# A change to a kernel

A Trainium2 kernel in raw Bass. Each change is traced through the code before it is run; then its result is given, and at the end why.

## The inputs

From the reference program:

~~~python
D_MODEL = 1024
BATCH = 1
SEQ = 256
DEPTH = 2
N_MIXERS = 4
GROUP_WIDTH = D_MODEL // N_MIXERS
HEADS = 4
HEAD_DIM = GROUP_WIDTH // HEADS
CONV_WIDTH = 3
SGU_CHUNK = 128
GLA_KEY_DIM = HEAD_DIM // 2
GLA_GATE_RANK = 16
GLA_GATE_NORMALIZER = 16.0
LA_CHUNK = 16
D_FF = 2816
N_EXPERTS = 8
TOP_K = 2
D_FF_EXPERT = 3584
N_MOD = 6
N_DENSE_LAYERS = (DEPTH + 1) // 2
N_MOE_LAYERS = DEPTH // 2
EPS = 1e-6
PROJ_SIZES = (
    GROUP_WIDTH, GROUP_WIDTH, GROUP_WIDTH,
    GROUP_WIDTH, GROUP_WIDTH,
    HEADS * GLA_KEY_DIM, HEADS * GLA_KEY_DIM, GROUP_WIDTH,
    GLA_GATE_RANK, GROUP_WIDTH,
    GROUP_WIDTH, GROUP_WIDTH, GROUP_WIDTH, GROUP_WIDTH,
)
IN_PROJ_WIDTH = sum(PROJ_SIZES)
N_EVEN = (DEPTH + 1) // 2
N_ODD = DEPTH // 2
RMS_EPS = 1e-6
GDN_HEADS = 4
GDN_DK = 128
GDN_DV = 128
GDN_QK_W = GDN_HEADS * GDN_DK
GDN_V_W = GDN_HEADS * GDN_DV
GDN_CONV = 4
GDN_CHUNK = 64
POOL_WINDOWS = (2, 4, 8, 16)
POOL_GROUPS = len(POOL_WINDOWS)
POOL_GROUP_W = 128
ATT_DH = 128
def setup_inputs(seed=0):
    out = dict(first_inputs(seed))
    for name, value in second_inputs(seed + 1).items():
        if name != "x":
            out[name + "_2"] = value
    return out
def setup_inputs(seed=0):
    import zlib
    import numpy as np
    out = dict(_drawn_inputs(seed))
    spreads = {}
    factors = {'norm_mix_g': 2.978,
     'norm_ffn_g': 3.814,
     'final_norm_g': 2.713,
     'sgu_norm_g': 8.0,
     'sgu_b': 8.0,
     'gla_b_gate': 6.918,
     'gla_norm_g': 8.0,
     'hgrn_lower_bounds': 5.284,
     'hgrn_norm_g': 8.0,
     'ada_b_2': 3.76,
     'norm_mix_2': 8.0,
     'norm_ffn_2': 6.972,
     'gdn_norm_2': 8.0,
     'pool_scale_2': 2.834,
     'att_q_norm_2': 8.0,
     'att_k_norm_2': 21.583,
     'ffn_conv_b_2': 26.535}
    for name, (base, spread) in spreads.items():
        noise = np.random.default_rng([zlib.crc32(name.encode()), seed]).standard_normal(out[name].shape)
        drawn = base * np.exp(spread * noise) if base else spread * noise
        out[name] = jnp.asarray(drawn.astype(out[name].dtype))
    for name, factor in factors.items():
        out[name] = (out[name] * factor).astype(out[name].dtype)
    return out
~~~

## The kernel

This version passes the check below. Parts that the changes do not touch are left out, as marked.

~~~python
from contextlib import ExitStack
import concourse.bass as bass
import numpy as np
from concourse import mybir
F32 = mybir.dt.float32
F32R = mybir.dt.float32r
ALU = mybir.AluOpType
ACT = mybir.ActivationFunctionType
AX = mybir.AxisListType.X
P = 128
D = 1024
KD = D // P
T = 256
NT = T // P
EPS = 1e-6
SLOT = 2048
COLS = 256
RING = 6
MODS = 6 * KD
MOD_SLOTS = MODS * P // COLS
MOD_LEAD = 2 * KD * P // COLS
# ... lines 22 to 31 left out
LA = 16
NCH = T // LA
HEADS = 4
ATT_HEADS = 8
# ... lines 36 to 42 stand in the diff
GLOW_COLUMN = 1792
GDN_QKV, GDN_Z, GDN_POOL = 6, 2, 2
PLAN = ("first0", "first1", "even", "odd")
LAYER = {"first0": 0, "first1": 1, "even": 0, "odd": 1}
class Steps:
    def __init__(self, sem, names):
        self.sem, self.names, self.count = sem, names.split(), 0
    def step(self, name):
        assert self.names[self.count % len(self.names)] == name, (name, self.names[self.count % len(self.names)])
        self.count += 1
        return self.sem, 1
    def at(self, name, use):
        return self.sem, use * len(self.names) + self.names.index(name) + 1
# ... lines 56 to 61 left out
def stream_plan(plan):
    at, place = 0, {}
    def put(name, n):
        nonlocal at
        place[name] = at
# ... lines 67 to 83 left out
def constant_columns():
    r = np.arange(P)
    row, col = r[:, None], r[None, :]
    out = {
        "ident": (row == col), "ones": np.ones((P, P)), "half_ones": (row // 64 == col // 64),
# ... lines 89 to 95 stand in the diff
    for qt in range(NT):
        for dil in (1, 4, 16):
# ... lines 98 to 115 left out
    at, out = 0, {}
# ... lines 117 to 120 left out
def build_program(nc, x_in, params_in, consts_in, stream_in, out, plan=PLAN):
    place = stream_plan(plan)
# ... lines 123 to 125 left out
    firsts = [n for n, kind in enumerate(plan) if kind.startswith("first")]
    with ExitStack() as ctx:
        def sb(name, shape):
            return ctx.enter_context(nc.sbuf_tensor(name, shape, F32))
        def sem(name):
            return ctx.enter_context(nc.semaphore(name))
        def steps(name, names):
            return Steps(sem(name), names)
# ... lines 134 to 143 left out
        proj = sb("proj", shapes["proj"])
        ff_hid = sb("ff_hid", shapes["ff_hid"])
        work = sb("work", shapes["work"])
        ring_r, yT_r, ff_hid_r, work_r = (rounded[name] for name in ("ring", "yT", "ff_hid", "work"))
        pflat = proj[:, :, :, :].rearrange("p a b t -> p (a b t)")
# ... lines 149 to 154 stand in the diff
        mod = sb("mod", [P, 4 * MODS])
        cond = sb("cond", [P, 2, KD])
        rstd = sb("rstd", [P, T])
        gain = sb("gain", [P, KD])
        lbs = sb("lbs", [P, 2, 2, 2])
# ... lines 160 to 169 stand in the diff
        def param(name, layer=0, layers=1):
            a, n = param_at[name]
            n //= layers
            return params[:, a + layer * n:a + (layer + 1) * n]
        taken = [0]
        def take(n):
            taken[0] += n
            assert taken[0] <= work_n, taken[0]
            return work[:, taken[0] - n:taken[0]]
        gb = take(T)
        ge = take(4 * T).rearrange("p (a t) -> p a t", a=4)
        gz, gt = ge[:, 0, :], ge[:, 1, :]
        gk = take(2 * T).rearrange("p (a t) -> p a t", a=2)
        gdecay = take(NCH)
        gq = take(4 * T).rearrange("p (h t) -> p h t", h=4)
        gqe = take(4 * T).rearrange("p (h t) -> p h t", h=4)
        hb, hkey = take(2 * T), take(2 * T)
        he = take(4 * 2 * T).rearrange("p (a n) -> p a n", a=4)
# ... lines 188 to 207 stand in the diff
        used = [taken[0]]
        taken[0] = 0
# ... lines 210 to 296 left out
        proj_act = steps("proj_act", "p")
# ... lines 298 to 306 left out
        zero_pool = steps("zero_pool", "zero")
        lb_vec = steps("lb_vec", "max d sum inv lb om")
        lb_act = steps("lb_act", "exp")
        glow_pe = steps("glow_pe", "glow z")
        gla_act = steps("gla_act", "glow t1 ln exps gate")
# ... lines 312 to 322 stand in the diff
        sgu_pe = steps("sgu_pe", "mix")
        conv_vec = steps("conv_vec", "cv c0 c1 c2 y")
# ... lines 325 to 330 left out
        for r, (here, used) in enumerate(((weights_here, weights_used), (again_here, sem("again_used")))):
            passes.append(dict(
                here=here, used=used,
# ... lines 334 to 362 left out
        att_pe = {s: steps(f"att_pe_{s}", s) for s in ("ms", "scores", "turned", "out")}
        att_act = {s: steps(f"att_act_{s}", s) for s in ("sq", "root", "v", "exp", "turned", "out")}
        att_vec = {s: steps(f"att_vec_{s}", s) for s in ("rn", "qk", "logit", "top", "neg", "inv", "prob")}
# ... lines 366 to 398 left out
        proj_before = [sum({"first0": 12, "first1": 12, "even": 10, "odd": 0}[k] for k in plan[:n])
# ... lines 400 to 450 left out
        def _(sp):
# ... lines 452 to 493 left out
        def _(pool):
            def first_mixers(l):
# ... lines 496 to 498 left out
                    pool.wait_ge(params_here, 16)
                if n:
# ... lines 501 to 527 stand in the diff
                for j in range(4):
                    d, lag = poolb[j % 2], 2 ** j
# ... lines 530 to 540 left out
                last.then_inc(*gdn_pool.step("count"))
# ... lines 542 to 572 left out
        def _(act):
# ... lines 574 to 583 left out
            def norm(n, which):
# ... lines 585 to 587 left out
                for k in range(KD):
                    if u:
                        act.wait_ge(*x_ready(u, k))
                    act.activation(hT[:, k, :], xT[:, k, :], ACT.Square).then_inc(*norm_act.step(f"q{k}"))
                act.wait_ge(*norm_pe.at("sum", u))
                act.activation(rstd[:, :], bank(4, 0, T), ACT.Sqrt, bias=EPS, scale=1.0 / D)\
                   .then_inc(*norm_act.step("root"))
# ... lines 595 to 601 left out
            def load_modulation(m, group, blocks=range(MOD_GROUP)):
                act.wait_ge(mod_part, group * MOD_GROUP + (parts_before(m) - MOD_GROUP + blocks[-1] + 1))
                for b in blocks:
# ... lines 605 to 614 stand in the diff
                act.activation(e[:, 0, :], dist[:, 0, :], ACT.Exp, scale=scale)
                act.activation(e[:, 1, :], dist[:, 0, :], ACT.Exp, scale=-scale)
# ... lines 617 to 620 left out
            def first_mixers(l):
# ... lines 622 to 628 stand in the diff
                act.activation(hz, proj[:, HF, :, :].rearrange("p a t -> p (a t)"), ACT.Exp, scale=-1.0)\
                   .then_inc(*hgrn_act.step("e"))
# ... lines 631 to 642 stand in the diff
                last.then_inc(*sgu_act.step("sq"))
# ... lines 644 to 664 stand in the diff
                    last = act.activation(h_tok[:, b // 2, b % 2 * 512:b % 2 * 512 + 512], bank(b), ACT.Copy)
# ... lines 666 to 670 left out
                act.wait_ge(*moe_pe.at("rows", 0))
# ... lines 672 to 676 left out
                last.then_inc(*moe_act.step("rows"))
# ... lines 678 to 742 left out
            def even_mixers(n):
# ... lines 744 to 770 left out
                for m in range(8):
                    last = act.activation(vb[:, m * P:m * P + P], pair[:, m * P:m * P + P], ACT.Copy,
                                          scale=beta[:, m:m + 1])
# ... lines 774 to 913 left out
        def _(pe):
            def mm(o, a, b, start=True, stop=True):
                return pe.matmul(o, lhsT=a, rhs=b, start=start, stop=stop, skip_group_check=True)
# ... lines 917 to 919 left out
            def product(at, to, src, token_major=False, ready=None):
                arrive(at)
                w = slot_k(at)
                for t in range(2):
                    for k in range(KD):
                        if ready and t == 0:
                            ready(k)
                        a, b = w[:, k, t * P:t * P + P], src[:, k, :]
                        if token_major:
# ... lines 929 to 939 stand in the diff
                    mod_done[0] += 1
                    at = place["mod_rest"] + s
                    arrive(at)
                    for t in range(2):
                        for k in range(KD):
                            last = mm(bank(7, 2 * s + t, 2 * s + t + 1), slot_k(at)[:, k, t * P:t * P + P],
                                      cond_of(0)[:, k:k + 1], k == 0, k == KD - 1)
                    last.then_inc(weights_used, 1)
# ... lines 948 to 953 left out
            def norm(n, which):
                u = norms.index((n, which))
                for k in range(KD):
                    pe.wait_ge(*norm_act.at(f"q{k}", u))
                    last = mm(bank(4, 0, T), const("ones"), hT[:, k, :], k == 0, k == KD - 1)
# ... lines 959 to 971 stand in the diff
                        a = (tt * nf + f) * P
# ... lines 973 to 1024 stand in the diff
                    normed(n, 0, k)
# ... lines 1026 to 1035 stand in the diff
                    for vt in range(2):
# ... lines 1037 to 1050 stand in the diff
            def even_mixers(n):
                for tt in range(NT):
# ... lines 1053 to 1174 left out
                def values_of(u):
                    hp, h, qt = u // 4, u // 2 % 2, u % 2
                    pe.wait_ge(*att_act["turned"].at("turned", u))
                    if u % 4 == 0:
                        pe.wait_ge(*att_act["v"].at("v", 3 * hp + 2))
                    if u:
                        pe.wait_ge(*att_act["out"].at("out", u - 1))
                    blocks = ATT_GROUPS * (qt + 1)
                    for b in range(blocks):
                        g, kt = b // (qt + 1), b % (qt + 1)
                        last = mm(bank(3, 0, P), vtok[:, hp % 2, g, kt, h * P:h * P + P], probT[:, u % 2, b, :],
                                  b == 0, b == blocks - 1)
                    last.then_inc(*att_pe["out"].step("out"))
# ... lines 1188 to 1424 left out
        def _(dve):
            def tt(o, a, b, op):
                return dve.tensor_tensor(o, a, b, op)
            def ts(o, a, s1, s2, op0, op1):
                return dve.tensor_scalar(o, a, s1, s2, op0, op1)
            def stt(o, a, s, b, op0, op1):
                return dve.scalar_tensor_tensor(o, a, s, b, op0, op1)
# ... lines 1432 to 1480 left out
            def lower_bounds():
# ... lines 1482 to 1495 left out
                ts(lbs[:, 1, 1, :], lbs[:, 1, 0, :], -1.0, 1.0, ALU.mult, ALU.add).then_inc(*lb_vec.step("om"))
                dve.wait_ge(*lb_vec.at("om", 0))
            def running(vec, l, run, log, dist, w):
# ... lines 1499 to 1501 left out
                c = run.rearrange("p (c i) -> p c i", i=LA)
                d = [dist[:, a, :].rearrange("p (c i) -> p c i", i=LA) for a in range(2)]
# ... lines 1504 to 1540 stand in the diff
                stt(yT[:, a:a + 2, :].rearrange("p a t -> p (a t)"), osq,
                    param("gla_norm_g" if m == "g" else "hgrn_norm_g", LAYER[plan[firsts[l]]], 2), gates[:, 0 if m == "g" else 1, :],
                    ALU.mult, ALU.mult).then_inc(*la_vec.step("y" + m))
            def first_mixers(l):
                n = firsts[l]
                def here(s):
                    dve.wait_ge(*proj_act.at("p", proj_before[n] + s))
                dve.wait_ge(*glow_pe.at("z", l))
                ts(gz, bank(5, 0, T), param("gla_b_gate", LAYER[plan[firsts[l]]], 2), None, ALU.add, ALU.bypass).then_inc(*gla_vec.step("z"))
                dve.wait_ge(*gla_vec.at("z", l))
                stt(gt, gz, -1.0, gz, ALU.mult, ALU.max).then_inc(*gla_vec.step("abs"))
                dve.wait_ge(*hgrn_act.at("e", l))
                ts(hz, hz, 1.0, None, ALU.add, ALU.bypass).then_inc(*hgrn_vec.step("add"))
                dve.wait_ge(*hgrn_vec.at("add", l))
                dve.reciprocal(hz, hz).then_inc(*hgrn_vec.step("sig"))
                dve.wait_ge(*hgrn_vec.at("sig", l))
# ... lines 1557 to 1559 left out
                last.then_inc(*hgrn_vec.step("f"))
                dve.wait_ge(*hgrn_vec.at("f", l))
                ts(hkey, hf, -1.0, 1.0, ALU.mult, ALU.add).then_inc(*hgrn_vec.step("key"))
                dve.wait_ge(*gla_act.at("ln", l))
                stt(gz, gz, 0.0, gt, ALU.min, ALU.subtract).then_inc(*gla_vec.step("min"))
                dve.wait_ge(*gla_vec.at("min", l))
                running(gla_vec, l, gb, gz, gd, T)
                dve.wait_ge(*hgrn_act.at("lnf", l))
                running(hgrn_vec, l, hb, hz, hd, 2 * T)
# ... lines 1569 to 1586 stand in the diff
                dve.tensor_reduce(sgu_s[:, 0:2], proj[:, SV, :, :], AX, ALU.add).then_inc(*sgu_vec.step("sum"))
                dve.wait_ge(*sgu_vec.at("sum", l))
                ts(sgu_s[:, 0:2], sgu_s[:, 0:2], 1.0 / T, None, ALU.mult, ALU.bypass).then_inc(*sgu_vec.step("mu"))
                dve.wait_ge(*sgu_vec.at("mu", l))
                for t in range(NT):
                    last = ts(vn[:, t, :], proj[:, SV, t, :], sgu_s[:, t:t + 1], None, ALU.subtract, ALU.bypass)
                last.then_inc(*sgu_vec.step("d"))
                dve.wait_ge(*sgu_act.at("root", l))
                dve.reciprocal(sgu_s[:, 6:8], sgu_s[:, 4:6]).then_inc(*sgu_vec.step("rs"))
                dve.wait_ge(*sgu_vec.at("rs", l))
                for t in range(NT):
# ... lines 1598 to 1626 stand in the diff
                   .then_inc(*moe_vec.step("copy"))
# ... lines 1628 to 1630 left out
                ts(top, top, -1.0, None, ALU.mult, ALU.bypass).then_inc(*moe_vec.step("neg"))
# ... lines 1632 to 1668 left out
            def experts(r):
# ... lines 1670 to 1701 left out
                def add(e, half):
# ... lines 1703 to 1709 left out
                    def step(i, u, c):
                        g = e * EXPERT_CHUNKS + i * 2 + u
                        two_on = not (isinstance(e, int) and e == EXPERTS - 1 and c in (EXPERT_CHUNKS - 2, EXPERT_CHUNKS - 1))
                        hidden_low(g, u)
                        if two_on:
                            low(0, 3 * u + 5, g + 2)
                        if not is_last(e, c):
                            hidden(g + 1, 1 - u, is_first(e, c) and c == 0)
                        if c == EXPERT_CHUNKS - 2 and not is_last(e):
                            tokens_low(e + 1)
                        if two_on:
                            low(1, 3 * u + 5, g + 2)
                        if not is_last(e, c):
                            low_down(3 * u + (5 if is_last(e, c + 1 if isinstance(c, int) else 0) else 7), g + 1)
                        if c in MOD_SUMS and r == 0 and next_layer < len(plan):
                            mod_parts(next_layer, e, [MOD_SUMS.index(c)])
                        if c in (0, 1) and not is_first(e):
                            add(e - 1, c)
                        if c == 1:
                            if not is_last(e):
                                one_hot(e + 1)
                            stt(put_back, spot_row[:, bass.ds(e, 1), :].rearrange("p a t -> p (a t)"),
                                partition, comb_row[:, bass.ds(e, 1), :].rearrange("p a t -> p (a t)"),
                                ALU.is_equal, ALU.mult).then_inc(m["backs"], 1)
# ... lines 1734 to 1997 left out
    place = stream_plan(plan)
# ... lines 1999 to 2008 left out
        at = place[f"in{n}"]
# ... lines 2010 to 2027 left out
        at = place[f"ffn{n}"]
# ... lines 2029 to 2056 left out
    both = range(2)
# ... lines 2058 to 2081 left out
    return np.ascontiguousarray(np.concatenate([out[k] for k in PARAM_COLUMNS], 1))
# ... lines 2083 to 2101 left out
~~~

## The check

Each version is built for the chip and then run in the instruction-level simulator with its race detector on. The run must end, and the outputs must be finite and agree with the reference within bounds. A version can fail by a data race, a semaphore race, a deadlock, NaN or inf, wrong values, a read of memory that it has not written, or a refusal by the build. The simulator fills memory that was never written with NaN and refuses most reads of bytes that still belong to an earlier tile. The race detector takes semaphore waits and drains, with what follows from them, as order. Queue order serves between TensorE's matmuls and transposes, except in the row-tile case below; on another engine it does not order a compute instruction's write after an earlier compute instruction's read, whatever the distance. It also counts as data races, when nothing orders them, two engines on one PSUM bank and 32-partition quadrant, reads included; two matmuls from different row tiles of one tiling mode into one bank and quadrant; and two Pool instructions in which different Q7 cores both read or both write the same 16 partitions, the cores being counted from each operand's start partition. A wait on an engine's compute instruction covers its earlier compute instructions. Most reads of SBUF or PSUM bytes last written under another tensor's name are refused, padding included.

## Change 1, to the kernel above

~~~diff
--- before.py
+++ after.py
@@ -36,7 +36,7 @@
 ATT_GROUPS = 3
 LEVELS = 7
 NEG = -1e30
-HF, HQ, HI, AQK, AV, SV, SU, CC, CX, CB, HG, AR = range(12)
+HF, HQ, HI, AQK, AV, SV, HG, AR, CC, CX, CB, SU = range(12)
 TOKEN_MAJOR = (HI, AV, SV)
 COLUMN_OF = {HF: 2320, HQ: 2064, HI: 2576, AQK: 1280, AV: 1536, SV: 1024, SU: 768, CC: 256, CX: 512, CB: 0,
              HG: 2832, AR: 1808}
@@ -89,7 +89,7 @@
         "upto": (row <= col), "before": (row < col),
         "same_chunk": (row // LA == col // LA) & (row <= col),
         "restart": np.tile((np.arange(2 * T) % LA != 0), (P, 1)),
-        "chunk_of": (row // LA == np.arange(P // LA)[None, :]),
+        "parity": (row // LA % 2 == np.arange(2)[None, :]),
         "levels": np.concatenate([((col >> l) & 1 == 1) & (row >> l == (col >> l) - 1) for l in range(LEVELS)], 1),
     }
     rel = []
@@ -149,6 +149,7 @@
         pflat_r = rounded["proj"][:, :, :, :].rearrange("p a b t -> p (a b t)")
         hT = sb("hT", shapes["hT"])
         xT = sb("xT", [P, KD, T])
+        h_heads = sb("h_heads", [P, NT * 4 * P + 5 * T])
         consts = sb("consts", [P, const_n])
         params = sb("params", [P, param_n])
         flag = ctx.enter_context(nc.sbuf_tensor("flag", [P, 1], mybir.dt.int32))
@@ -160,10 +161,14 @@
         lbw = sb("lbw", [P, 5, 2])
         ff_silu = sb("ff_silu", [P, 4, T])
         ff_mid = sb("ff_mid", [P, 4, T])
-        banks = [ctx.enter_context(nc.psum_tensor(f"bank{i}", [P, 512], F32)) for i in range(6)]
+        banks = {i: ctx.enter_context(nc.psum_tensor(f"bank{i}", [P, 512], F32)) for i in (0, 1, 4, 5)}
+        mid = ctx.enter_context(nc.psum_tensor("bank23", [P, 1024], F32))
         pair = ctx.enter_context(nc.psum_tensor("bank67", [P, 1024], F32))
         def bank(i, a=0, b=512):
-            return banks[i][:, a:b] if i < 6 else pair[:, 512 * (i - 6) + a:512 * (i - 6) + b]
+            if i in banks:
+                return banks[i][:, a:b]
+            two, half = (mid, i - 2) if i < 4 else (pair, i - 6)
+            return two[:, 512 * half + a:512 * half + b]
         def const(name):
             a, n = const_at[name]
             return consts[:, a:a + n]
@@ -188,20 +193,23 @@
         hz, hf = he[:, 0, :], he[:, 1, :]
         hk = take(4 * T).rearrange("p (a n) -> p a n", a=2)
         hdecay = take(2 * NCH)
-        hq = take(4 * T).rearrange("p (f h t) -> p f h t", f=2, h=2)
-        hqe = take(4 * T).rearrange("p (f h t) -> p f h t", f=2, h=2)
-        v_chunks = hT[:, :, :].rearrange("p k t -> p (k t)")
-        state = take(NCH * T)
-        hd = state[:, 0:4 * T].rearrange("p (a n) -> p a n", a=2)
-        gd = state[:, 4 * T:6 * T].rearrange("p (a t) -> p a t", a=2)
-        ku_tok = take(2 * T)
-        glow = ku_tok[:, 0:T]
+        hq, hqe = take(2 * T), take(2 * T)
+        h_state = take(2 * NCH * 64)
+        hd = h_state[:, 0:4 * T].rearrange("p (a n) -> p a n", a=2)
+        gd = h_state[:, 4 * T:6 * T].rearrange("p (a t) -> p a t", a=2)
+        h_state = h_state.rearrange("p (f c v) -> p f c v", f=2, c=NCH)
+        g_state = take(NCH * 64).rearrange("p (c v) -> p c v", c=NCH)
+        g_values, h_values = (take(NT * 2 * T).rearrange("p (t a v) -> p t a v", t=NT, a=2) for _ in range(2))
+        gku_tok, hku_tok = h_heads[:, NT * 4 * P + 4 * T:], take(2 * T)
+        glow = hku_tok[:, 0:T]
+        h_scores = h_heads[:, 0:NT * 4 * P].rearrange("p (t n) -> p t n", t=NT)
+        h_osq, h_orn = (h_heads[:, NT * 4 * P + a * 2 * T:NT * 4 * P + (a + 1) * 2 * T] for a in range(2))
         sgu_w = take(4 * P).rearrange("p (h t) -> p h t", h=HEADS)
         sgu_s = take(8)
-        scores = ff_silu[:, :, :].rearrange("p a t -> p (a t)").rearrange("p (t n) -> p t n", t=NT)
+        g_scores = ff_silu[:, :, :].rearrange("p a t -> p (a t)").rearrange("p (t n) -> p t n", t=NT)
         gates = ff_mid[:, :, :].rearrange("p a t -> p (a t)").rearrange("p (m n) -> p m n", m=2)
-        osq = ff_hid[:, 0:2, :].rearrange("p a t -> p (a t)")
-        orn = ff_hid[:, 2:4, :].rearrange("p a t -> p (a t)")
+        g_osq = ff_hid[:, 0:2, :].rearrange("p a t -> p (a t)")
+        g_orn = ff_hid[:, 2:4, :].rearrange("p a t -> p (a t)")
         vn = take(2 * T).rearrange("p (t d) -> p t d", t=NT)
         cv = take(2 * T).rearrange("p (f t) -> p f t", f=2)
         cacc = take(2 * T).rearrange("p (f t) -> p f t", f=2)
@@ -312,11 +320,13 @@
         gla_vec = steps("gla_vec", "z abs min run dist ku")
         hgrn_act = steps("hgrn_act", "e lnf exps gate")
         hgrn_vec = steps("hgrn_vec", "add sig f key run dist ku")
-        v_pool = steps("v_pool", "vg0 vg1 vh0 vh1")
-        la_pe = steps("la_pe", " ".join(f"{n}{m}" for m in "gh" for n in ("tr", "sa", "sb", "u0", "u1", "o", "ms")))
-        la_act = steps("la_act", " ".join(f"{n}{m}" for m in "gh" for n in ("ku", "osq", "root")))
-        la_vec = steps("la_vec", " ".join(f"{n}{m}" for m in "gh" for n in (
-            ["sa", "sb"] + [f"st{c}" for c in range(1, NCH)] + ["rn", "on", "y"])))
+        v_pool = steps("v_pool", "vh vg")
+        la_pe = steps("la_pe", "trg sag sbg trh sah sbh og oh msg msh")
+        la_act = steps("la_act", "kug kuh osqg osqh rootg rooth")
+        la_row = steps("la_row", " ".join(f"{m}{q}" for m in ("g", "h0", "h1") for q in range(8)))
+        la_vec = steps("la_vec", "sag sbg sah sbh " +
+                       " ".join(f"st{m}{c}" for m in ("g", "h0", "h1") for c in range(1, NCH)) +
+                       " rng ong yg rnh onh yh")
         sgu_pool = steps("sgu_pool", "w")
         sgu_act = steps("sgu_act", "sq root")
         sgu_vec = steps("sgu_vec", "sum mu d rs vn mix y")
@@ -501,27 +511,18 @@
                     pool.wait_ge(*mod_rest.at("m", n))
                 else:
                     pool.wait_ge(mod_part, KD)
-                for buf in (gq, gqe, hq, hqe):
-                    last = pool.memset(buf, 0.0)
-                last.then_inc(*zero_pool.step("zero"))
+                pool.memset(gq, 0.0)
+                pool.memset(gqe, 0.0).then_inc(*zero_pool.step("zero"))
                 pool.tensor_tensor(sgu_w, param("sgu_w", LAYER[plan[firsts[l]]], 2).rearrange("p (h t) -> p h t", h=HEADS),
                                    const("upto").unsqueeze(1).to_broadcast([P, HEADS, P]), ALU.mult)\
                     .then_inc(*sgu_pool.step("w"))
-                for m, slot in (("g", AV), ("h", HI)):
-                    if m == "g":
-                        pool.wait_ge(*proj_act.at("p", proj_before[n] + 11))
+                for m, slot, values in (("h", HI, h_values), ("g", AV, g_values)):
+                    pool.wait_ge(*proj_act.at("p", proj_before[n] + slot))
                     for tt in range(NT):
-                        if m == "g" and tt == 0:
-                            pass
-                        elif tt == 1:
-                            pool.wait_ge(*la_pe.at("u0" + m, l))
-                        else:
-                            pool.wait_ge(*la_pe.at("u1g", l))
-                        pool.tensor_tensor(
-                            v_chunks.rearrange("p (c v) -> p c v", c=8),
-                            proj[:, slot, tt, :].unsqueeze(1).to_broadcast([P, 8, T]),
-                            const("chunk_of").unsqueeze(2).to_broadcast([P, 8, T]), ALU.mult)\
-                            .then_inc(*v_pool.step(f"v{m}{tt}"))
+                        last = pool.tensor_tensor(values[:, tt, :, :],
+                                                  proj[:, slot, tt, :].unsqueeze(1).to_broadcast([P, 2, T]),
+                                                  const("parity").unsqueeze(2).to_broadcast([P, 2, T]), ALU.mult)
+                    last.then_inc(*v_pool.step("v" + m))
             def even_mixers(n):
                 pool.wait_ge(*proj_act.at("p", proj_before[n] + 9))
                 src = poolx
@@ -605,10 +606,10 @@
                     act.dma_start(mod_ring[:, b, :],
                                   stream_in[bass.ds(group * MOD_GROUP + (place[f"mod{m}"] + b), 1)]
                                   .rearrange("a p n -> p (a n)")).then_inc(mod_here[b], 16)
-            def evacuate(n, slots):
+            def evacuate(n, slots, places=4):
                 for s in slots:
                     act.wait_ge(weights_used, place[f"in{n}"] + s + 1)
-                    act.activation(proj[:, s, :, :], bank(s % 4).rearrange("p (a t) -> p a t", a=2), ACT.Copy)\
+                    act.activation(proj[:, s, :, :], bank(s % places).rearrange("p (a t) -> p a t", a=2), ACT.Copy)\
                        .then_inc(*proj_act.step("p"))
             def exps(l, steps_act, steps_vec, decay, dist, run, e, scale):
                 act.wait_ge(*steps_vec.at("dist", l))
@@ -622,7 +623,7 @@
                 n = firsts[l]
                 act.wait_ge(*glow_pe.at("glow", l))
                 act.activation(glow[0:16, :], bank(4, 0, T)[0:16, :], ACT.Copy).then_inc(*gla_act.step("glow"))
-                evacuate(n, [HF])
+                evacuate(n, [HF], 2)
                 act.wait_ge(*gla_vec.at("abs", l))
                 act.activation(gt, gt, ACT.Exp, scale=-1.0).then_inc(*gla_act.step("t1"))
                 act.wait_ge(*proj_act.at("p", proj_before[n] + HF))
@@ -631,12 +632,12 @@
                 act.wait_ge(*gla_act.at("t1", l))
                 act.activation(gt, gt, ACT.Ln, bias=1.0).then_inc(*gla_act.step("ln"))
                 exps(l, gla_act, gla_vec, gdecay, gd, gb, ge, 1.0 / 16.0)
-                evacuate(n, [HQ])
+                evacuate(n, [HQ], 2)
                 act.wait_ge(*hgrn_vec.at("key", l))
                 act.activation(hz, hf, ACT.Ln).then_inc(*hgrn_act.step("lnf"))
-                evacuate(n, [HI, AQK])
+                evacuate(n, [HI, AQK], 2)
                 exps(l, hgrn_act, hgrn_vec, hdecay, hd, hb, he, 1.0)
-                evacuate(n, [AV, SV])
+                evacuate(n, [AV, SV], 2)
                 act.wait_ge(*sgu_vec.at("d", l))
                 for tt in range(NT):
                     last = act.activation(cacc[:, tt, :], vn[:, tt, :], ACT.Square, accum_out=sgu_s[:, 2 + tt:3 + tt])
@@ -644,21 +645,29 @@
                 act.wait_ge(*sgu_act.at("sq", l))
                 act.activation(sgu_s[:, 4:6], sgu_s[:, 2:4], ACT.Sqrt, bias=EPS, scale=1.0 / T)\
                    .then_inc(*sgu_act.step("root"))
-                evacuate(n, [SU, CC, CX, CB, HG, AR])
+                act.wait_ge(*la_pe.at("trg", l))
+                act.activation(gku_tok, bank(5, 0, T), ACT.Copy).then_inc(*la_act.step("kug"))
+                evacuate(n, [HG], 2)
+                act.wait_ge(*la_pe.at("trh", l))
+                act.activation(hku_tok, bank(5), ACT.Copy).then_inc(*la_act.step("kuh"))
+                evacuate(n, [AR], 2)
                 act.wait_ge(*proj_act.at("p", proj_before[n] + AR))
                 act.activation(gates[:, 0, :], proj[:, AR, :, :].rearrange("p a t -> p (a t)"), ACT.Silu)\
                    .then_inc(*gla_act.step("gate"))
                 act.activation(gates[:, 1, :], proj[:, HG, :, :].rearrange("p a t -> p (a t)"), ACT.Silu)\
                    .then_inc(*hgrn_act.step("gate"))
-                for m in "gh":
-                    w = 2 * P if m == "g" else 4 * P
-                    act.wait_ge(*la_pe.at("tr" + m, l))
-                    act.activation(ku_tok[:, 0:w], bank(5, 0, w), ACT.Copy).then_inc(*la_act.step("ku" + m))
-                    act.wait_ge(*la_pe.at("o" + m, l))
-                    act.activation(osq, bank(5), ACT.Square).then_inc(*la_act.step("osq" + m))
-                    act.wait_ge(*la_pe.at("ms" + m, l))
-                    act.activation(orn, bank(4), ACT.Sqrt, bias=EPS, scale=1.0 / 64)\
-                       .then_inc(*la_act.step("root" + m))
+                evacuate(n, [CC], 2)
+                act.wait_ge(*la_pe.at("og", l))
+                act.activation(g_osq, bank(5), ACT.Square).then_inc(*la_act.step("osqg"))
+                evacuate(n, [CX], 2)
+                act.wait_ge(*la_pe.at("oh", l))
+                act.activation(h_osq, bank(6), ACT.Square).then_inc(*la_act.step("osqh"))
+                act.wait_ge(*la_pe.at("msg", l))
+                act.activation(g_orn, bank(4), ACT.Sqrt, bias=EPS, scale=1.0 / 64).then_inc(*la_act.step("rootg"))
+                evacuate(n, [CB], 2)
+                act.wait_ge(*la_pe.at("msh", l))
+                act.activation(h_orn, bank(4), ACT.Sqrt, bias=EPS, scale=1.0 / 64).then_inc(*la_act.step("rooth"))
+                evacuate(n, [SU], 2)
             def router(n):
                 act.wait_ge(*moe_pe.at("turned", 0))
                 for b in range(4):
@@ -929,11 +938,11 @@
                             a, b = src[:, k, t * P:t * P + P], w[:, k, :]
                         last = mm(to[:, t * T:t * T + T], a, b, k == 0, k == KD - 1)
                 last.then_inc(weights_used, 1)
-            def project(n, slots, token_major=()):
+            def project(n, slots, token_major=(), places=4):
                 for s in slots:
-                    if s >= 4:
-                        pe.wait_ge(*proj_act.at("p", proj_before[n] + s - 4))
-                    product(place[f"in{n}"] + s, bank(s % 4), hT, s in token_major)
+                    if s >= places:
+                        pe.wait_ge(*proj_act.at("p", proj_before[n] + s - places))
+                    product(place[f"in{n}"] + s, bank(s % places), hT, s in token_major)
             def modulate(count):
                 for _ in range(min(count, MOD_SLOTS - MOD_LEAD - mod_done[0])):
                     s = mod_done[0]
@@ -959,13 +968,11 @@
                 last.then_inc(*norm_pe.step("sum"))
             def normed(n, which, k):
                 pe.wait_ge(*shift_act.at(f"h{k}", 2 * n + which))
-            def la(l, m, between):
-                n = firsts[l]
-                key, q, qe = (gk, gq, gqe) if m == "g" else (hk, hq, hqe)
-                slot = AV if m == "g" else HI
-                pe.wait_ge(*(gla_vec if m == "g" else hgrn_vec).at("ku", l))
+            def turn_keys(l, m):
+                key, last_of = (gk, gla_vec) if m == "g" else (hk, hgrn_vec)
+                pe.wait_ge(*last_of.at("ku", l))
                 if m == "h":
-                    pe.wait_ge(*la_vec.at("ong", l))
+                    pe.wait_ge(*la_act.at("kug", l))
                 nf = 1 if m == "g" else 2
                 for tt in range(NT):
                     for f in range(nf):
@@ -973,52 +980,81 @@
                         last = pe.transpose(bank(5, a, a + P), key[:, 1, f * T + tt * P:f * T + tt * P + P],
                                             const("ident"))
                 last.then_inc(*la_pe.step("tr" + m))
-                for tt, b in ((0, 4), (1, 6)):
-                    if tt == 1 and m == "g":
-                        pe.wait_ge(*sgu_vec.at("mix", l))
-                    if m == "g":
-                        last = mm(bank(b).rearrange("p (h t) -> p h t", h=4), key[:, 0, tt * P:tt * P + P],
-                                  q[:, :, tt * P:tt * P + P])
-                    else:
-                        for f in range(2):
-                            last = mm(bank(b, f * T, f * T + T).rearrange("p (h t) -> p h t", h=2),
-                                      key[:, 0, f * T + tt * P:f * T + tt * P + P], q[:, f, :, tt * P:tt * P + P])
-                    last.then_inc(*la_pe.step(("sa", "sb")[tt] + m))
-                pe.wait_ge(*la_act.at("ku" + m, l))
+            def within_chunks(l, m):
                 if m == "g":
-                    pe.wait_ge(*proj_act.at("p", proj_before[n] + 11))
-                for tt in range(NT):
-                    pe.wait_ge(*v_pool.at(f"v{m}{tt}", l))
-                    if tt == 1:
-                        pe.wait_ge(*la_vec.at("st8" + m, l))
-                    for b in range(4):
-                        if m == "g":
-                            last = mm(bank(b), ku_tok[:, tt * P:tt * P + P], v_chunks[:, b * 512:b * 512 + 512])
-                        else:
-                            f, half = b // 2, b % 2
-                            v = v_chunks.rearrange("p (c v) -> p c v", c=8)[:, 4 * half:4 * half + 4, f * P:f * P + P]
-                            last = mm(bank(b).rearrange("p (c v) -> p c v", c=4),
-                                      ku_tok[:, (tt * 2 + f) * P:(tt * 2 + f) * P + P], v)
-                    last.then_inc(*la_pe.step(f"u{tt}" + m))
-                    between()
-                pe.wait_ge(*la_vec.at("st15" + m, l))
-                st = state.rearrange("p (c v) -> p c v", c=NCH)
+                    for tt, b in ((0, 4), (1, 6)):
+                        mm(bank(b).rearrange("p (h t) -> p h t", h=4), gk[:, 0, tt * P:tt * P + P],
+                           gq[:, :, tt * P:tt * P + P]).then_inc(*la_pe.step(("sa", "sb")[tt] + m))
+                    return
+                for half, b in ((0, 4), (1, 6)):
+                    step, r = ("sa", "sb")[half], slice(64 * half, 64 * half + 64)
+                    pe.wait_ge(*la_vec.at(step + "g", l))
+                    for f in range(2):
+                        for tt in range(NT):
+                            a, c = (f * NT + tt) * P, slice(f * T + tt * P, f * T + tt * P + P)
+                            last = mm(bank(b, a, a + P), hk[r, 0, c], hq[r, c])
+                    last.then_inc(*la_pe.step(step + m))
+            def updates(l, m, to_head, keys_of, values_of):
+                for q in range(8):
+                    tt, j = divmod(q, 4)
+                    r, a = slice(32 * j, 32 * j + 32), (j % 2 * 8 + tt * 4 + j // 2 * 2) * 64
+                    if q >= 2:
+                        pe.wait_ge(*la_row.at(f"{m}{q - 2}", l))
+                    for h, rows in to_head:
+                        last = mm(mid[rows, a:a + 2 * 64].rearrange("p (a v) -> p a v", a=2),
+                                  keys_of(r, tt, h), values_of(r, tt, h))
+                    last.then_inc(*la_row.step(f"{m}{q}"))
+            def g_updates(l):
+                pe.wait_ge(*la_act.at("kug", l))
+                pe.wait_ge(*v_pool.at("vg", l))
+                pe.wait_ge(*sgu_vec.at("mix", l))
+                updates(l, "g", [(h, slice(32 * h, 32 * h + 32)) for h in range(HEADS)],
+                        lambda r, tt, h: gku_tok[r, tt * P + 32 * h:tt * P + 32 * h + 32],
+                        lambda r, tt, h: g_values[r, tt, :, 64 * h:64 * h + 64])
+            def h_updates(l, f):
+                if f == 0:
+                    pe.wait_ge(*la_act.at("kuh", l))
+                    pe.wait_ge(*v_pool.at("vh", l))
+                    pe.wait_ge(*la_vec.at(f"stg{NCH - 1}", l))
+                else:
+                    pe.wait_ge(*la_vec.at(f"sth0{NCH - 1}", l))
+                updates(l, f"h{f}", [(half, slice(64 * half, 64 * half + 64)) for half in range(2)],
+                        lambda r, tt, half: hku_tok[r, (tt * 2 + f) * P + 64 * half:(tt * 2 + f) * P + 64 * half + 64],
+                        lambda r, tt, half: h_values[r, tt, :, f * P + 64 * half:f * P + 64 * half + 64])
+            def read_out(l, m):
+                if m == "g":
+                    b, slot, scores = 5, AV, g_scores
+                    pe.wait_ge(*la_act.at("kuh", l))
+                    pe.wait_ge(*la_vec.at(f"stg{NCH - 1}", l))
+                else:
+                    b, slot, scores = 6, HI, h_scores
+                    pe.wait_ge(*la_vec.at(f"sth1{NCH - 1}", l))
                 for half in range(2):
+                    rows = slice(64 * half, 64 * half + 64)
                     for vt in range(2):
                         h = 2 * vt + half
                         for tt in range(NT):
                             a = vt * T + tt * P
-                            mm(bank(5, a, a + P)[64 * half:64 * half + 64, :], proj[:, slot, tt, h * 64:h * 64 + 64],
+                            mm(bank(b, a, a + P)[rows, :], proj[:, slot, tt, h * 64:h * 64 + 64],
                                scores[:, tt, h * P:h * P + P], vt == 0 and tt == 0, False)
-                        for c in range(1, NCH):
-                            a = vt * T + c * LA
-                            rq = qe[:, h, c * LA:c * LA + LA] if m == "g" else qe[:, vt, half, c * LA:c * LA + LA]
-                            last = mm(bank(5, a, a + LA)[64 * half:64 * half + 64, :], st[:, c, h * 64:h * 64 + 64],
-                                      rq, False, c == NCH - 1)
+                    for c in range(1, NCH):
+                        t = slice(c * LA, c * LA + LA)
+                        if m == "g":
+                            last = mm(bank(b).rearrange("p (a t) -> p a t", a=2)[rows, :, t], g_state[:, c - 1, :],
+                                      gqe[:, half:HEADS:2, t], False, c == NCH - 1)
+                            continue
+                        for f in range(2):
+                            a = f * T + c * LA
+                            last = mm(bank(b, a, a + LA)[rows, :], h_state[rows, f, c - 1, :], hqe[rows, a:a + LA],
+                                      False, c == NCH - 1)
                 last.then_inc(*la_pe.step("o" + m))
-                between()
+            def head_squares(l, m):
                 pe.wait_ge(*la_act.at("osq" + m, l))
-                mm(bank(4), const("half_ones"), osq).then_inc(*la_pe.step("ms" + m))
+                if m == "g":
+                    pe.wait_ge(*la_vec.at("sah", l))
+                else:
+                    pe.wait_ge(*la_act.at("rootg", l))
+                mm(bank(4), const("half_ones"), g_osq if m == "g" else h_osq).then_inc(*la_pe.step("ms" + m))
             def first_mixers(l):
                 n = firsts[l]
                 for k in range(KD):
@@ -1026,10 +1062,13 @@
                     last = mm(bank(4, 0, T)[0:16, :], param("w_glow", LAYER[plan[firsts[l]]], 2)[:, k * 16:k * 16 + 16], hT[:, k, :],
                               k == 0, k == KD - 1)
                 last.then_inc(*glow_pe.step("glow"))
-                project(n, [0], TOKEN_MAJOR)
+                project(n, [0], TOKEN_MAJOR, 2)
                 pe.wait_ge(*gla_act.at("glow", l))
                 mm(bank(5, 0, T), param("gla_w_gate", LAYER[plan[firsts[l]]], 2)[0:16, :], glow[0:16, :]).then_inc(*glow_pe.step("z"))
-                project(n, range(1, 12), TOKEN_MAJOR)
+                project(n, range(1, 6), TOKEN_MAJOR, 2)
+                turn_keys(l, "g")
+                within_chunks(l, "g")
+                project(n, [6], TOKEN_MAJOR, 2)
                 pe.wait_ge(*sgu_vec.at("vn", l))
                 pe.wait_ge(*sgu_pool.at("w", l))
                 for half in range(2):
@@ -1037,14 +1076,25 @@
                         h = 2 * vt + half
                         for tt in range(NT):
                             a = vt * T + tt * P
-                            last = mm(bank(6, a, a + P)[64 * half:64 * half + 64, :], vn[:, tt, h * 64:h * 64 + 64],
+                            last = mm(bank(2, a, a + P)[64 * half:64 * half + 64, :], vn[:, tt, h * 64:h * 64 + 64],
                                       sgu_w[:, h, :])
                 last.then_inc(*sgu_pe.step("mix"))
-                count = 0 if n else 1
-                modulate(count * 2)
-                la(l, "g", lambda: modulate(count * 2))
-                modulate(count * 2)
-                la(l, "h", lambda: modulate(count * 2))
+                turn_keys(l, "h")
+                within_chunks(l, "h")
+                g_updates(l)
+                project(n, [7], TOKEN_MAJOR, 2)
+                h_updates(l, 0)
+                project(n, [8], TOKEN_MAJOR, 2)
+                read_out(l, "g")
+                h_updates(l, 1)
+                project(n, [9], TOKEN_MAJOR, 2)
+                read_out(l, "h")
+                head_squares(l, "g")
+                project(n, [10], TOKEN_MAJOR, 2)
+                head_squares(l, "h")
+                project(n, [11], TOKEN_MAJOR, 2)
+                if n == 0:
+                    modulate(MOD_SLOTS - MOD_LEAD)
                 pe.wait_ge(*conv_vec.at("y", l))
                 pe.wait_ge(*sgu_vec.at("y", l))
                 pe.wait_ge(*la_vec.at("yh", l))
@@ -1504,37 +1554,38 @@
                 shape = [P, w // LA, LA]
                 tt(d[0], c, c[:, :, LA // 2:LA // 2 + 1].to_broadcast(shape), ALU.subtract)
                 tt(d[1], c[:, :, LA - 1:LA].to_broadcast(shape), c, ALU.subtract).then_inc(*vec.step("dist"))
-            def la(l, m):
-                n = firsts[l]
+            def mask_scores(l, m):
                 mask = const("same_chunk").unsqueeze(1).to_broadcast([P, HEADS, P])
-                for t, b in ((0, 4), (1, 6)):
-                    s = ("sa", "sb")[t] + m
-                    dve.wait_ge(*la_pe.at(s, l))
-                    tt(scores[:, t, :].rearrange("p (h t) -> p h t", h=4), bank(b).rearrange("p (h t) -> p h t", h=4),
-                       mask, ALU.mult).then_inc(*la_vec.step(s))
-                st = state.rearrange("p (c v) -> p c v", c=NCH)
+                for u, b in ((0, 4), (1, 6)):
+                    step = ("sa", "sb")[u] + m
+                    dve.wait_ge(*la_pe.at(step, l))
+                    if m == "g":
+                        o, a = g_scores[:, u, :].rearrange("p (h t) -> p h t", h=4), bank(b).rearrange("p (h t) -> p h t", h=4)
+                        last = tt(o, a, mask, ALU.mult)
+                    else:
+                        a = bank(b).rearrange("p (f t n) -> p f t n", f=2, t=NT)
+                        o = h_scores.rearrange("p t (f h n) -> p f t h n", f=2, h=2)[:, :, :, u, :]
+                        for f in range(2):
+                            last = tt(o[:, f], a[:, f], mask[:, 0:NT, :], ALU.mult)
+                    last.then_inc(*la_vec.step(step))
+            def states(l, m, state, decay):
+                dve.wait_ge(*la_row.at(f"{m}7", l))
                 for c in range(1, NCH):
-                    t, cc = divmod(c - 1, 8)
-                    if cc == 0:
-                        dve.wait_ge(*la_pe.at(f"u{t}" + m, l))
-                    if c > 1:
-                        dve.wait_ge(*la_vec.at(f"st{c - 1}" + m, l))
-                    for f in range(1 if m == "g" else 2):
-                        if m == "g":
-                            part, cols = bank(cc // 2, cc % 2 * T, cc % 2 * T + T), slice(0, T)
-                            decay = gdecay[:, c - 1:c]
-                        else:
-                            part = bank(f * 2 + cc // 4, cc % 4 * P, cc % 4 * P + P)
-                            cols, decay = slice(f * P, f * P + P), hdecay[:, f * NCH + c - 1:f * NCH + c]
-                        if c == 1:
-                            last = dve.tensor_copy(st[:, c, cols], part)
-                        else:
-                            last = stt(st[:, c, cols], st[:, c - 1, cols], decay, part, ALU.mult, ALU.add)
-                    last.then_inc(*la_vec.step(f"st{c}" + m))
+                    tt_, j, odd = (c - 1) // 8, (c - 1) // 2 % 4, (c - 1) % 2
+                    a = (j % 2 * 8 + tt_ * 4 + j // 2 * 2 + odd) * 64
+                    update = mid[:, a:a + 64]
+                    if c == 1:
+                        last = dve.tensor_copy(state[:, 0, :], update)
+                    else:
+                        dve.wait_ge(*la_vec.at(f"st{m}{c - 1}", l))
+                        last = stt(state[:, c - 1, :], state[:, c - 2, :], decay[:, c - 1:c], update, ALU.mult, ALU.add)
+                    last.then_inc(*la_vec.step(f"st{m}{c}"))
+            def normed_heads(l, m):
+                osq, orn, b = (g_osq, g_orn, 5) if m == "g" else (h_osq, h_orn, 6)
                 dve.wait_ge(*la_act.at("root" + m, l))
                 dve.reciprocal(orn, orn).then_inc(*la_vec.step("rn" + m))
                 dve.wait_ge(*la_vec.at("rn" + m, l))
-                tt(osq, bank(5), orn, ALU.mult).then_inc(*la_vec.step("on" + m))
+                tt(osq, bank(b), orn, ALU.mult).then_inc(*la_vec.step("on" + m))
                 dve.wait_ge(*la_vec.at("on" + m, l))
                 dve.wait_ge(*(gla_act if m == "g" else hgrn_act).at("gate", l))
                 a = 4 if m == "g" else 6
@@ -1569,18 +1620,16 @@
                 dve.wait_ge(*zero_pool.at("zero", l))
                 here(AQK)
                 dve.wait_ge(*gla_act.at("exps", l))
+                scale = float(32 ** -0.5)
                 for h in range(4):
                     r = slice(32 * h, 32 * h + 32)
                     for buf, e in ((gq, 0), (gqe, 3)):
-                        stt(buf[r, h, :], proj[r, AQK, 0, :], float(32 ** -0.5), ge[r, e, :], ALU.mult, ALU.mult)
+                        stt(buf[r, h, :], proj[r, AQK, 0, :], scale, ge[r, e, :], ALU.mult, ALU.mult)
                 tt(gk[:, 0, :], proj[:, AQK, 1, :], ge[:, 1, :], ALU.mult)
                 tt(gk[:, 1, :], proj[:, AQK, 1, :], ge[:, 2, :], ALU.mult).then_inc(*gla_vec.step("ku"))
                 dve.wait_ge(*hgrn_act.at("exps", l))
-                for f in range(2):
-                    for h in range(2):
-                        r = slice(64 * h, 64 * h + 64)
-                        for buf, e in ((hq, 0), (hqe, 3)):
-                            tt(buf[r, f, h, :], proj[r, HQ, f, :], he[r, e, f * T:f * T + T], ALU.mult)
+                for buf, e in ((hq, 0), (hqe, 3)):
+                    tt(buf, proj[:, HQ, :, :].rearrange("p a t -> p (a t)"), he[:, e, :], ALU.mult)
                 tt(hk[:, 0, :], hkey, he[:, 1, :], ALU.mult)
                 tt(hk[:, 1, :], hkey, he[:, 2, :], ALU.mult).then_inc(*hgrn_vec.step("ku"))
                 here(SV)
@@ -1598,29 +1647,36 @@
                     last = stt(vn[:, t, :], vn[:, t, :], sgu_s[:, 6 + t:7 + t], param("sgu_norm_g", LAYER[plan[firsts[l]]], 2),
                                ALU.mult, ALU.mult)
                 last.then_inc(*sgu_vec.step("vn"))
-                here(CB)
-                tt(cv, proj[:, CC, :, :], proj[:, CX, :, :], ALU.mult).then_inc(*conv_vec.step("cv"))
+                mask_scores(l, "g")
+                dve.wait_ge(*sgu_pe.at("mix", l))
+                bias = param("sgu_b", LAYER[plan[firsts[l]]], 2).rearrange("p (v t) -> p v t", v=2).unsqueeze(2).to_broadcast([P, 2, 2, P])
+                tt(cv.rearrange("p v (t i) -> p v t i", t=2), bank(2).rearrange("p (v t i) -> p v t i", v=2, t=2),
+                   bias, ALU.add).then_inc(*sgu_vec.step("mix"))
+                mask_scores(l, "h")
+                states(l, "g", g_state, gdecay)
+                for f in range(2):
+                    states(l, f"h{f}", h_state[:, f, :, :], hdecay[:, f * NCH:f * NCH + NCH])
+                here(CX)
+                tt(vn, proj[:, CC, :, :], proj[:, CX, :, :], ALU.mult).then_inc(*conv_vec.step("cv"))
                 dve.wait_ge(*conv_vec.at("cv", l))
                 w = param("conv_w", LAYER[plan[firsts[l]]], 2).rearrange("p (f k) -> p f k", f=2)
                 for f in range(2):
-                    last = ts(cacc[:, f, :], cv[:, f, :], w[:, f, 2:3], None, ALU.mult, ALU.bypass)
+                    last = ts(cacc[:, f, :], vn[:, f, :], w[:, f, 2:3], None, ALU.mult, ALU.bypass)
                 last.then_inc(*conv_vec.step("c0"))
                 for back in (1, 2):
                     dve.wait_ge(*conv_vec.at(f"c{back - 1}", l))
                     for f in range(2):
-                        last = stt(cacc[:, f, back:T], cv[:, f, 0:T - back], w[:, f, 2 - back:3 - back],
+                        last = stt(cacc[:, f, back:T], vn[:, f, 0:T - back], w[:, f, 2 - back:3 - back],
                                    cacc[:, f, back:T], ALU.mult, ALU.add)
                     last.then_inc(*conv_vec.step(f"c{back}"))
+                normed_heads(l, "g")
+                here(CB)
                 dve.wait_ge(*conv_vec.at("c2", l))
                 tt(yT[:, 0:2, :], cacc, proj[:, CB, :, :], ALU.mult).then_inc(*conv_vec.step("y"))
-                dve.wait_ge(*sgu_pe.at("mix", l))
-                bias = param("sgu_b", LAYER[plan[firsts[l]]], 2).rearrange("p (v t) -> p v t", v=2).unsqueeze(2).to_broadcast([P, 2, 2, P])
-                tt(cv.rearrange("p v (t i) -> p v t i", t=2), bank(6).rearrange("p (v t i) -> p v t i", v=2, t=2),
-                   bias, ALU.add).then_inc(*sgu_vec.step("mix"))
+                normed_heads(l, "h")
+                here(SU)
                 dve.wait_ge(*sgu_vec.at("mix", l))
                 tt(yT[:, 2:4, :], cv, proj[:, SU, :, :], ALU.mult).then_inc(*sgu_vec.step("y"))
-                la(l, "g")
-                la(l, "h")
             def router(n):
                 dve.wait_ge(*moe_pe.at("logits", 0))
                 dve.tensor_copy(logits, bank(4, 0, 16).rearrange("p (t e) -> p t e", t=NT))\
~~~

### Trace

1. Hunks in order.
- Slot renumbering: HG=6, AR=7, CC=8, CX=9, CB=10, SU=11.
- Constant `parity` (2 columns) replaces `chunk_of` (8).
- New SBUF tensor `h_heads` [128, 2304].
- PSUM: banks 0, 1, 4, 5 stay single; `mid` holds 2–3 and `pair` 6–7.
- Work views: packed `hq`/`hqe`, separate states, values, scores and squares.
- Step lists `v_pool`, `la_pe`, `la_act`, `la_row`, `la_vec`.
- Pool: fewer memsets, parity values.
- ACT: two-bank evacuation, reordered copies and roots.
- PE: two-bank projection, `turn_keys`, `within_chunks`, `updates`, `read_out`, `head_squares`, one late `modulate`.
- DVE: `mask_scores`, `states`, `normed_heads`, packed `hq`, reordered SGU and conv.

2. Space. The removed takes are 2048 (`hq`, `hqe`) + 4096 + 512 = 6656 floats. The new ones are 1024 + 2048 + 1024 + 2048 + 512 = 6656. The `taken[0] <= work_n` assertion therefore sees the same number. `h_heads` adds 9216 bytes per partition; the total cannot be formed from what is printed. PSUM is 4 + 2 + 2 = 8 banks.

3. Views of `h_heads`: scores 0:1024, `h_osq` 1024:1536, `h_orn` 1536:2048, `gku_tok` 2048:2304. These are disjoint, and 256 columns is what `bank(5, 0, T)` supplies.

4. Do the step names match issue order? PE issues trg, sag, sbg, trh, sah, sbh, og, oh, msg, msh, as listed. ACT issues kug, kuh, osqg, osqh, rootg, rooth. DVE issues the four masks, stg1–15, sth01–15, sth11–15, then rn/on/y for g and h. Pool issues vh, vg. `la_row` is g0–7, h00–07, h10–17. The assertions in `step` hold.

5. Slots. ACT evacuates 0, 1, 2, 3, 4, 5, 6, 7, 8, 9, 10, 11 in that order, so each `at("p", proj_before[n] + s)` names the right count. PE slot s waits on s−2 and uses bank s%2: slot 2 waits on 0, slot 7 on 5, slot 11 on 9. The stream builder for the column order is left out; `COLUMN_OF` is keyed by slot.

6. Deadlock, first half? PE projects 1–5; slot 5 needs AQK evacuated. ACT reaches that after the gla `exps`, which needs the DVE distances; DVE runs `running(gla_vec...)` before waiting on `lnf`. ACT then needs sgu `d`, which DVE gives after `here(SV)`. PE's `trg` needs gla `ku`, earlier on DVE. ACT takes `trg`, copies kug and evacuates HG. PE's mix needs `vn`, which needs only the sgu root.

7. Deadlock, second half? PE trh needs kug; sah needs DVE sag; g_updates needs DVE mix. None of these depends on slot 7. Slot 7 then frees ACT's AR, and h_updates(0) needs kuh and stg15. Slot 8, then og, lets ACT pass `osqg`. h_updates(1) needs sth015, slot 9 needs AR, and oh needs sth115. msg needs osqg and DVE sah; slot 10 needs CC; msh needs osqh and rootg. ACT issues rootg before CB and waits on msh only after it. DVE asks for CX, rootg, CB, rooth, SU in ACT's order. No cycle appears.

8. Row tiles in `updates`. q=0: j=0, a=0, bank 2. q=1: j=1, a=512, bank 3. q=2: j=2, a=128, bank 2, after `la_row` q0. q=4: j=0, tt=1, a=256, after q2. q=7: j=3, a=896, ending at 1024, after q5. Two row tiles therefore never write one bank unordered. Within one q only the column tile changes. Across groups, h0 waits on stg15 and h1 on sth015, and g waits on sgu mix for bank 2.

9. Do these updates land where DVE reads? For c=1, a=0 (j=0, even). For c=8: tt=0, j=3, odd, a=(8+2+1)*64=704, the second half of q3's output at 640. For c=15: tt_=1, j=3, even, a=896. This agrees. `parity` zeroes the other 16-row chunk of the 32 rows. Head mapping: g rows 32h with values 64h; h rows 64·half with values f·128+64·half, which is head 2f+half. The recurrence uses decay c−1, as the removed one did.

10. `within_chunks` h: half 0 contracts rows 0–63 into bank 4 and half 1 rows 64–127 into bank 6, so the row tiles use different banks. `pe.wait_ge(*la_vec.at(step + "g", l))` covers DVE's reads of g scores. The mask output is regrouped to f, t, h with h=u, matching `scores[:, tt, h * P:...]` with h=2·vt+half.

11. `read_out` accumulation. The first matmul of each half sets start, clearing bank bits on its own two quadrants (the Trainium skill's PSUM page gives bank × written quadrants as the zero region). Other intra products find clear bits and overwrite; chunk products add. For g, `gqe` is zero outside rows 32h, so a K=128 product with `g_state` picks one head; `half:HEADS:2` gives heads half and half+2. For h, halves differ in row tile but also in output quadrants, 0–63 against 64–127.

12. Is the K=64 product at rows 64–127 after a K=128 product in the same quadrants of bank 6 unordered? The full-height product occupies all four row groups, so the two overlap in the array and are not distinct row tiles of one mode; queue order serves. This is the least certain access.

13. PSUM sharing. Bank 5: z is read before gla `ku`; kug precedes trh (`la_act.at("kug")`); kuh precedes og; osqg precedes DVE's ong through rootg. Bank 6: DVE sbh precedes oh through sth115; ACT's osqh precedes DVE's onh through rooth. Bank 4: sah precedes msg, and rootg precedes msh. Bank 2: mix is read before g_updates. Bank 7 takes only `modulate`: formerly 2+6+2+6=16 slots, now 24−8=16.

14. SBUF reuse. `h_state` covers `hd` and `gd`; DVE writes it after both `exps` waits. `glow` lies in `hku_tok`, rewritten by ACT after trh, which follows PE's glow product. `vn` is rewritten by conv after the sgu mix wait. `cacc` is rewritten after the root wait. `hT` is no longer overwritten by Pool, so late projections read it intact. Both value buffers are complete before `v_pool`, which PE waits for. State indices 0–14 are written and read; 15 is neither.

15. Engines and alignment: Pool reads and writes only SBUF; new operand partitions start at 0, 32, 64 or 96. Earlier users of bank 6 and of the work bytes from the preceding layer are partly left out; the first write of bank 6 now comes behind the wait on gla `ku`.

16. Weighing: no printed line fails. The riskiest access is the row-tiled `updates` into banks 2 and 3, closed by `pe.wait_ge(*la_row.at(f"{m}{q - 2}", l))`. Residual risk lies in the mixed-height accumulation of bank 6, the SBUF total and unseen lines. The forecast is a pass.

Verdict before the run: it passes the check (chance of passing: 77 in 100).

### Result

The version passed the check. It also gave the right result on a Trainium2 chip.

## Why change 1 passed

A near version failed with a data race:

~~~text
PsumBankConflict: PSUM bank conflict (core 0): PE WRITE(bank23) and the earlier DVE READ(bank23) both use PSUM bank 4, partitions 0-31, and nothing orders them: the earlier instruction is DVE instruction #71 and engine PE is only synchronized with DVE instructions through #66.
Prior Instruction I-10688 : DVE TensorCopy wait:S[la_row]>=1 out=[dt.float32@work_set+11056:[[16888, 128], [1, 64]]] in=[dt.float32@bank23_set:[[1024, 128], [1, 64]]]  update:S[la_vec]++1
[cut]
~~~

From that version to this one:

~~~diff
--- before.py
+++ after.py
@@ -1570,7 +1570,7 @@
                     last.then_inc(*la_vec.step(step))
             def states(l, m, state, decay):
+                dve.wait_ge(*la_row.at(f"{m}7", l))
                 for c in range(1, NCH):
                     tt_, j, odd = (c - 1) // 8, (c - 1) // 2 % 4, (c - 1) % 2
-                    dve.wait_ge(*la_row.at(f"{m}{tt_ * 4 + j}", l))
                     a = (j % 2 * 8 + tt_ * 4 + j // 2 * 2 + odd) * 64
                     update = mid[:, a:a + 64]
~~~

The weakest place is `mid`, which PE fills and DVE reads. In `updates`, q0, q2, q4 and q6 of every group write the first half of `mid`, at columns 0, 128, 256 and 384. `pe.wait_ge(*la_row.at(f"{m}{q - 2}", l))` orders those PE writes among themselves but waits on no DVE read.

`dve.wait_ge(*la_row.at(f"{m}7", l))` before the loop in `states` keeps DVE out until all eight updates are done. In the other direction, `h_updates` waits for `stg15`, then `sth015`, before refilling `mid`.

The near version waited per state for `tt_ * 4 + j`. Its c=1 TensorCopy carries `wait:S[la_row]>=1`, g0 alone, and reads columns 0–63. PE was synchronized with DVE only through #66, while the copy is #71. The PE write is not named; likely it is g2, which needs only g0. The columns differ, but the bank and partitions 0–31 are shared. "PSUM bank 4" is the first half of `mid`, allocated after four single banks.

The deciding rule is in the message and on the Trainium skill's PSUM page: two engines may not access one bank and quadrant at once, reads included, whatever the columns.

The trace in hindsight. The verdict came from steps 7, 8 and 13, but the DVE read of `mid` against PE's later updates of the same group was never tested; step 8 tested it only across groups. Step 16's "closed by" `la_row.at(f"{m}{q - 2}", l)` closes only PE against PE; the line for DVE is the wait on `{m}7`. Step 13 "Bank 7 takes only `modulate`" holds inside `first_mixers` alone: `even_mixers` reads `pair` up to column 1023. Step 6 leaves out mix's wait on `sgu_pool` `w`.

Recounted and right: 6656 floats, 9216 bytes, columns 704 and 896, 16 modulation slots.

The pass settles the SBUF total and step 12's mixed-height accumulation. Steps 5 and 15 rested partly on left-out lines.

To carry over. When PE writes PSUM in steps and another engine reads the earlier pieces, check that each read is ordered against PE's later writes to the same bank and quadrant; a wait for the piece being read, or for disjoint columns, is not enough.
